# A change to a kernel

A Trainium2 kernel in Tile. Each change is traced through the code before it is run; then its result is given, and at the end why.

## The inputs

From the reference program:

~~~python
D_MODEL = 2048
BATCH = 1
SEQ = 256
DEPTH = 1
CHUNK = 64
HG_HEADS = 8
HG_DK = 128
HG_DV = 128
HG_WIDTH = HG_HEADS * HG_DV
AT_HEADS = 16
AT_DH = 64
AT_WIDTH = AT_HEADS * AT_DH
LEFT_CHUNKS = 8
BAND = (LEFT_CHUNKS + 1) * CHUNK
REL_CLIP = 256
N_REL = 2 * REL_CLIP + 1
D_FF = 4 * D_MODEL
N_BRANCH = 2
EPS = 1e-6
D_IN = 4 * HG_WIDTH + 3 * AT_WIDTH + N_BRANCH * D_MODEL
SPLIT_POINTS = (HG_WIDTH, 2 * HG_WIDTH, 3 * HG_WIDTH, 4 * HG_WIDTH,
                4 * HG_WIDTH + AT_WIDTH, 4 * HG_WIDTH + 2 * AT_WIDTH, 4 * HG_WIDTH + 3 * AT_WIDTH)
GRID_W = 64
GM_GROUPS = 8
GM_HEAD = 128
GM_WIDTH = GM_GROUPS * GM_HEAD
CHUNK_2 = 128
NA_HEADS = 16
NA_HEAD_DIM = 64
NA_WIDTH = NA_HEADS * NA_HEAD_DIM
NA_KR = 8
NA_KC = 16
IN_COLS = 2 * GM_WIDTH + 3 * NA_WIDTH + N_BRANCH * D_MODEL
D_FF_2 = 5504
CONV_W = 3
RMS_EPS = 1e-6
LN_EPS = 1e-5
NEG_INF = -1e30
_drawn_inputs = setup_inputs
def setup_inputs(seed=0):
    out = dict(first_inputs(seed))
    for name, value in second_inputs(seed + 1).items():
        if name != "x":
            out[name + "_2"] = value
    return out
def setup_inputs(seed=0):
    import zlib
    import numpy as np
    out = dict(_drawn_inputs(seed))
    spreads = {}
    factors = {'hg_norm_w': 6.794,
     'rel_bias': 5.947,
     'norm_mix_w': 4.459,
     'gm_ln_b_2': 8.0,
     'conv_b_2': 8.0,
     'norm_mlp_w': 8.0}
    for name, (base, spread) in spreads.items():
        noise = np.random.default_rng([zlib.crc32(name.encode()), seed]).standard_normal(out[name].shape)
        drawn = base * np.exp(spread * noise) if base else spread * noise
        out[name] = __import__('jax').numpy.asarray(drawn.astype(out[name].dtype))
    for name, factor in factors.items():
        out[name] = (out[name] * factor).astype(out[name].dtype)
    return out
~~~

## The kernel

This version passes the check below. Parts that the changes do not touch are left out, as marked.

~~~python
import numpy as np
from contextlib import ExitStack
import concourse.bass as bass
import concourse.tile as tile
from concourse import mybir
F32 = mybir.dt.float32
F32R = mybir.dt.float32r
U8 = mybir.dt.uint8
AF = mybir.ActivationFunctionType
ALU = mybir.AluOpType
AX = mybir.AxisListType
PSUM = bass.MemoryType.PSUM
P = 128
T = 256
D = 2048
KT = D // P
NFF1 = 8192 // P
NFF2 = 5504 // P
EPS = 1e-6
LN_EPS = 1e-5
NEG = -1e30
GATES_AHEAD = 2
WARM = 10
HALF = 1024
CHUNK = 8
FF2_CHUNKS = [8, 8, 8, 8, 7, 2, 2]
CV = {}
# ... lines 28 to 33 left out
CV_W = _at
class Half:
    def __init__(self, src, n, emit):
        self.src, self.n, self.emit = src, n, emit
class Builder:
    AHEAD = 3
    DMA_AHEAD = 6
    def __init__(self, ctx, tc, io):
        self.tc, self.nc, self.io = tc, tc.nc, io
        pool = lambda name, bufs, **k: ctx.enter_context(tc.tile_pool(name=name, bufs=bufs, **k))
# ... lines 44 to 60 left out
    def name(self, s):
        self.serial += 1
        return f"{s}_{self.serial}"
    def big(self, s, dt=F32, shape=(P, 8, T)):
        return self.big_p.tile(list(shape), dt, tag="big", name=self.name(s))
    def h4(self, s, shape):
        return self.h4_p.tile(list(shape), F32, tag="h4", name=self.name(s))
    def mid(self, s, shape=(P, 512)):
        return self.mid_p.tile(list(shape), F32, tag="mid", name=self.name(s))
    def t256(self, s):
        return self.t_p.tile([P, T], F32, tag="t", name=self.name(s))
    def col(self, s, n=2):
        return self.s_p.tile([P, n], F32, tag="s", name=self.name(s))
    def sm(self, s):
        return self.sm_p.tile([P, 512], F32, tag="sm", name=self.name(s))
    def cv(self, name, i=0):
        at, _ = CV[name]
        return self.cvec[:, at + i : at + i + 1]
    def parts(self, name, n):
        return [self.big_p.tile([P, 4, 2, T], F32R, tag="big", name=self.name(name)) for _ in range(n // 4)]
    def split(self, hi, lo, src, scale=None):
        nc = self.nc
        if scale is None:
            nc.scalar.activation(hi, src, AF.Copy)
            nc.vector.tensor_tensor(lo, src, hi.bitcast(F32), ALU.subtract)
        else:
            nc.scalar.activation(hi, src, AF.Copy, scale=scale)
            nc.vector.scalar_tensor_tensor(out=lo, in0=src, scalar=scale, in1=hi.bitcast(F32),
                                           op0=ALU.mult, op1=ALU.subtract)
    def split_x(self, tiles, m, src, scale=None, n=1):
        t, j = tiles[m // 4], m % 4
        if n == 1:
            self.split(t[:, j, 0, :], t[:, j, 1, :], src, scale)
        else:
            self.split(t[:, j : j + n, 0, :], t[:, j : j + n, 1, :], src, scale)
    def add(self, x):
        self.prog.append(x)
    def mm3(self, out, wh, wl, x, start, stop):
        nc = self.nc
        both = x.rearrange("p a t -> p (a t)")
        if stop:
            nc.tensor.matmul(out[:, :T], lhsT=wl, rhs=x[:, 0, :], start=False, stop=False)
            nc.tensor.matmul(out, lhsT=wh, rhs=both, start=start, stop=True)
        else:
            nc.tensor.matmul(out, lhsT=wh, rhs=both, start=start, stop=False)
            nc.tensor.matmul(out[:, :T], lhsT=wl, rhs=x[:, 0, :], start=False, stop=False)
    def unit_b(self, arr, u, x, evict, delay=1, small=False):
        box = {}
        def emit(i):
            def go(wh, wl):
                if i == 0:
                    box["ps"] = self.sm("mms") if small else self.mm_p.tile([P, 512], F32, tag="mm", name=self.name("mm"))
                ps = box["ps"]
                for j in range(8):
                    kt = 8 * i + j
                    w = slice(j * P, (j + 1) * P)
                    self.mm3(ps, wh[:, w], wl[:, w], x(kt), kt == 0, kt == 15)
                if i == 1:
                    self.later(delay, lambda: evict(ps))
            return go
        return [Half(arr[2 * u + i], HALF, emit(i)) for i in range(2)]
    def units(self, units, wave=0):
        for i in range(2):
            for u in units[:wave]:
                self.add(u[i])
        for u in units[wave:]:
            self.add(u[0])
            self.add(u[1])
    def group(self, srcs, n_k, x, evict, delay=1, small=False):
        box = {}
        def emit(i, n):
            def go(wh, wl):
                nc = self.nc
                if i == 0:
                    box["ps"] = [self.sm("mma") if small else self.mm_p.tile([P, 512], F32, tag="mm", name=self.name("mma"))
                                 for _ in range(2)]
                for j in range(n):
                    kt = 2 * i + j
                    xt = x(kt)
                    w = slice(j * 512, (j + 1) * 512)
                    for tt in range(2):
                        ps = box["ps"][tt]
                        ts = slice(tt * P, (tt + 1) * P)
                        nc.tensor.matmul(ps, lhsT=xt[:, 1, ts], rhs=wh[:, w], start=kt == 0, stop=False)
                        nc.tensor.matmul(ps, lhsT=xt[:, 0, ts], rhs=wh[:, w], start=False, stop=False)
                        nc.tensor.matmul(ps, lhsT=xt[:, 0, ts], rhs=wl[:, w], start=False, stop=kt == n_k - 1)
                if 2 * i + n == n_k:
                    self.later(delay, lambda: evict(box["ps"]))
            return go
        for i, src in enumerate(srcs):
            n = min(2, n_k - 2 * i)
            self.add(Half(src, n * 512, emit(i, n)))
    def to_features(self, z):
        out = []
        for half in range(2):
            ps = self.sm("tr")
            for j in range(2):
                for tt in range(2):
                    c = (2 * half + j) * P
                    self.nc.tensor.transpose(ps[:, j * T + tt * P : j * T + (tt + 1) * P], z[tt][:, c : c + P], self.ident)
            out.append(ps)
        return out
    def split_features(self, tiles, m, ps, scale=None):
        src = ps.rearrange("p (m t) -> p m t", m=2)
        if scale is not None:
            t = self.mid("sf")
            for j in range(2):
                self.nc.scalar.activation(t[:, j * T : (j + 1) * T], ps[:, j * T : (j + 1) * T], AF.Copy, scale=scale(m + j))
            src = t.rearrange("p (m t) -> p m t", m=2)
        self.split_x(tiles, m, src, n=2)
    def sum_squares(self, out, src):
        junk = self.mid("sq")
        self.nc.scalar.activation(junk, src, AF.Square, accum_out=out)
    def joined(self, ps, r=None):
        nc = self.nc
        t, z = self.t256("t"), self.t256("z")
        nc.scalar.activation(t, ps[:, T:], AF.Copy)
        nc.vector.tensor_tensor(z, ps[:, :T], t, ALU.add)
        if r is not None:
            nc.vector.tensor_tensor(z, z, r, ALU.mult)
        return z
    def later(self, ticks, fn):
        self.due.append((self.tick + ticks, fn))
    def start_bg(self, gen, period=1.0, phases=1):
        self.bgs.append([gen, period, -1.0, phases, False])
    def step_bg(self):
        for b in list(self.bgs):
            if b[2] >= 0 and b[2] // b[1] != (b[2] - 1) // b[1]:
                if next(b[0], self) is self:
                    self.bgs.remove(b)
                b[4] = b[3] == 2
            b[2] += 1
    def step_bg_second(self):
        for b in list(self.bgs):
            if b[4]:
                b[4] = False
                if next(b[0], self) is self:
                    self.bgs.remove(b)
    def drain_bg(self):
        while self.bgs:
            self.flush(self.tick + 1)
            for b in list(self.bgs):
                if next(b[0], self) is self:
                    self.bgs.remove(b)
    def flush(self, tick):
        self.active = [g for g in self.active if next(g, self) is not self]
        now = [fn for at, fn in self.due if at <= tick]
        self.due = [d for d in self.due if d[0] > tick]
        for fn in now:
            g = fn()
            if g is not None and next(g, self) is not self:
                self.active.append(g)
    def run(self):
        nc = self.nc
        halves = [x for x in self.prog if isinstance(x, Half)]
        raws, parts = {}, {}
        def dma(i, part=None):
            if i < len(halves):
                h = halves[i]
                if not part:
                    raws[i] = self.raw_p.tile([P, HALF], F32, tag="raw", name=self.name("raw"))
                s = slice(0, h.n) if part is None else slice(512 * part, 512 * part + 512)
                nc.sync.dma_start(raws[i][:, s], h.src[:, s])
        def prep(i, part=None):
            if i < len(halves):
                if not part:
                    wh = self.w_p.tile([P, HALF], F32R, tag="wh", name=self.name("wh"))
                    wl = self.w_p.tile([P, HALF], F32R, tag="wl", name=self.name("wl"))
                    parts[i] = (wh, wl)
                wh, wl = parts[i]
                s = slice(0, halves[i].n) if part is None else slice(512 * part, 512 * part + 512)
                self.split(wh[:, s], wl[:, s], raws[i][:, s])
                if part != 0:
                    raws.pop(i)
# ... lines 235 to 252 left out
    def square(self, src, scale=None):
        sq = self.t256("sq")
        self.nc.scalar.activation(sq, src, AF.Square, **({} if scale is None else {"scale": scale}))
        return sq
    def add_square(self, key, sq, first, engine=None):
        acc = self.st[key]
        if first:
            (engine or self.nc.gpsimd).tensor_copy(acc, sq)
        else:
            (engine or self.nc.gpsimd).tensor_tensor(acc, acc, sq, ALU.add)
    def new_acc(self, key):
        self.st[key] = self.r_p.tile([P, T], F32, tag="acc", name=self.name("acc"), bufs=2)
    def row(self, s):
        return self.r_p.tile([P, T], F32, tag="r", name=self.name(s))
    def over_features(self, acc):
        ps = self.sm("rs")
        self.nc.tensor.matmul(ps[:, :T], lhsT=self.ones, rhs=acc, start=True, stop=True)
        return ps
    def rsqrt_eps(self, out, src, scale, preload=True):
        if preload:
            self.nc.scalar.preload_act_table_set("natural_log_exp_and_others")
        self.nc.scalar.activation(out, src, AF.Ln, scale=scale, bias=self.eps)
        self.nc.scalar.activation(out, out, AF.Exp, scale=-0.5)
    def newton(self, y, x):
        nc = self.nc
        t = self.t256("nw")
        nc.vector.tensor_tensor(t, y, y, ALU.mult)
        nc.vector.scalar_tensor_tensor(out=t, in0=t, scalar=-0.5, in1=x, op0=ALU.mult, op1=ALU.mult)
        nc.vector.scalar_tensor_tensor(out=y, in0=t, scalar=1.5, in1=y, op0=ALU.add, op1=ALU.mult)
    def make_r(self, acc, preload=True):
        ps = self.over_features(acc)
        yield
        r, x = self.row("rstd"), self.t256("ms")
        self.rsqrt_eps(r, ps[:, :T], 1.0 / D, preload)
        self.nc.vector.tensor_scalar(x, ps[:, :T], 1.0 / D, EPS, ALU.mult, ALU.add)
        self.newton(r, x)
        self.st["R"] = r
    def rows_to_cols(self, r):
        nc = self.nc
        ps = self.sm("rc")
        for tt in range(2):
            nc.tensor.matmul(ps[:, tt : tt + 1], lhsT=r[0:1, tt * P : (tt + 1) * P], rhs=self.ones[0:1, 0:1],
                             start=True, stop=True)
        yield
        c = self.r_p.tile([P, 2], F32, tag="rc", name=self.name("rcol"), bufs=2)
        nc.vector.tensor_copy(c, ps[:, 0:2])
        self.st["rc"] = c
    def rsqrt_cols(self, y, x, preload=True):
        nc = self.nc
        self.rsqrt_eps(y, x, 1.0, preload)
        nc.vector.tensor_scalar(x, x, EPS, None, ALU.add)
        t = self.col("nw", x.shape[-1])
        nc.vector.tensor_tensor(t, y, y, ALU.mult)
        nc.vector.scalar_tensor_tensor(out=t, in0=t, scalar=-0.5, in1=x, op0=ALU.mult, op1=ALU.mult)
        nc.vector.scalar_tensor_tensor(out=y, in0=t, scalar=1.5, in1=y, op0=ALU.add, op1=ALU.mult)
    def mean_square(self, ss):
        x = self.col("ms")
        self.nc.vector.tensor_reduce(out=x, in_=ss, op=ALU.add, axis=AX.X)
        self.nc.vector.tensor_scalar(x, x, 1.0 / D, None, ALU.mult)
        return x
    def cols_to_row(self, c):
        nc = self.nc
        diag, ps = self.t256("diag"), self.sm("row")
        for tt in range(2):
            s = slice(tt * P, (tt + 1) * P)
            nc.vector.tensor_scalar(diag[:, s], self.ident, c[:, tt : tt + 1], None, ALU.mult)
        yield
        nc.tensor.matmul(ps[:, :T], lhsT=self.ones, rhs=diag, start=True, stop=True)
        yield
        r = self.row("R")
        nc.vector.tensor_copy(r, ps[:, :T])
        self.st["R"] = r
    def begin(self, dma, prep):
        nc, io, st = self.nc, self.io, self.st
        const = lambda name, shape, dt=F32: self.const.tile(shape, dt, name=name)
        self.cvec = const("cvec", [P, CV_W])
        self.ones = const("ones", [P, P])
        self.eps = const("eps", [P, 1])
        self.ident = const("ident", [P, P])
        self.masks = const("masks", [P, 6, P], U8)
# ... lines 333 to 338 left out
        part = lambda a, at, n: a[at // 8][:, at % 8 : at % 8 + n, :]
        def load(a, n, engine=nc.sync):
            engine.dma_start(part(x, a, n), io["xT"][:, a : a + n, :])
        def scaled(a, n):
            for kt in range(a, a + n):
                nc.scalar.activation(part(xg, kt, 1), part(x, kt, 1), AF.Copy, scale=self.cv("norm_mix_w", kt))
        def split_scaled(kt):
            hi, lo = (st["x"][kt // 4][:, kt % 4, i, :] for i in range(2))
            src, g = x[kt // 8][:, kt % 8, :], self.cv("norm_mix_w", kt)
            nc.vector.tensor_scalar(hi, src, g, None, ALU.mult)
            nc.vector.scalar_tensor_tensor(out=lo, in0=src, scalar=g, in1=hi.bitcast(F32), op0=ALU.mult, op1=ALU.subtract)
        def split(a, n):
            hi, lo = (st["x"][a // 4][:, a % 4 : a % 4 + n, i, :] for i in range(2))
            nc.vector.tensor_copy(hi, part(xg, a, n))
            nc.vector.tensor_tensor(lo, part(xg, a, n), hi.bitcast(F32), ALU.subtract)
# ... lines 354 to 384 left out
        sq = [self.big("xsq") for _ in range(2)]
        a = [part(sq, 4 * q, 4).rearrange("p k t -> p (k t)") for q in range(4)]
        def squares():
# ... lines 388 to 391 left out
            for q in range(4):
                nc.scalar.activation(part(sq, 4 * q, 4), part(x, 4 * q, 4), AF.Square)
                if q:
                    nc.vector.tensor_tensor(a[0], a[0], a[q], ALU.add)
# ... lines 396 to 400 left out
            yield
            nc.gpsimd.tensor_copy(self.masks, m)
            nc.gpsimd.memset(self.scan, 1.0)
            nc.gpsimd.memset(self.scan[:, 0:1], 0.0)
            nc.gpsimd.memset(self.scan[:, P : P + 1], 0.0)
        self.active.append(squares())
    def x_of(self, key):
        st = self.st
        return lambda kt: st[key][kt // 4][:, kt % 4]
    def ev(self, key, h, scale=None):
        nc, st = self.nc, self.st
        def go(ps):
            if h == 0:
                st[key] = self.big(key)
            out = st[key][:, h, :]
            t = self.t256("t")
            nc.scalar.activation(t, ps[:, T:], AF.Copy)
            nc.vector.tensor_tensor(t, ps[:, :T], t, ALU.add)
            if scale is None:
                nc.vector.tensor_tensor(out, t, st["R"], ALU.mult)
            else:
                nc.vector.scalar_tensor_tensor(out=out, in0=t, scalar=scale, in1=st["R"], op0=ALU.mult, op1=ALU.mult)
        return go
    def ev_a(self, key, n):
        nc, st = self.nc, self.st
        def go(ps):
            if n == 0:
                st[key] = self.big(key, shape=(P, 2, 1024))
            for tt in range(2):
                nc.vector.tensor_scalar(st[key][:, tt, n * 512 : (n + 1) * 512], ps[tt], st["rc"][:, tt : tt + 1], None, ALU.mult)
        return go
    def set(self, key):
        self.add(lambda: self.st.__setitem__(key, True))
    def first(self):
        nc, io, st = self.nc, self.io, self.st
        w = io["w_in"]
        x = self.x_of("x")
        def chain():
            yield from self.make_r(st.pop("acc"))
            yield
            yield from self.rows_to_cols(st["R"])
        b = lambda key, name, h, scale=None, delay=1: self.unit_b(w[key], h, x, self.ev(name, h, scale), delay)
        self.add(lambda: self.later(6, chain))
        self.units([self.unit_b(w["hf"], h, x, self.ev("zf", h), max(1, 3 - h), h in (4, 5)) for h in range(8)], wave=6)
        self.add(lambda: self.start_bg(self.hg_gate()))
        self.units([b("hq", "zq", h) for h in range(8)])
        self.add(lambda: self.start_bg(self.hg_scores(), 2))
        for n in range(2):
            self.group([w["hi"][8 * n + i] for i in range(8)], KT, x, self.ev_a("hv", n))
        self.units([b("hg", "zg", h) for h in range(8)])
        self.set("hg_in")
        self.units([b("aq", "aq", h, 0.125) for h in range(8)])
        self.units([b("ak", "ak", h) for h in range(8)])
        for n in range(2):
            self.group([w["av"][8 * n + i] for i in range(8)], KT, x, self.ev_a("av", n))
        self.add(lambda: self.start_bg(self.attention(P), 1.4, 2))
        self.merge(w["ga"], w["gb"], io["w_br"], x)
        self.out_proj(io["w_out"], io["xt"], "norm_mlp_w")
        self.ffn1()
    def hg_gate(self):
        nc, st = self.nc, self.st
        yield
        l0, l1 = self.cvec[:, CV["lb0"][0] : CV["lb0"][0] + 8], self.cvec[:, CV["lb1"][0] : CV["lb1"][0] + 8]
        mx, e0, e1 = self.col("mx", 8), self.col("e0", 8), self.col("e1", 8)
        lb = self.const.tile([P, 8], F32, name="lb")
        omlb = self.const.tile([P, 8], F32, name="omlb")
        nc.vector.tensor_tensor(mx, l0, l1, ALU.max)
        nc.vector.tensor_tensor(e0, l0, mx, ALU.subtract)
# ... lines 469 to 479 left out
        for h in range(8):
            nc.vector.tensor_scalar(zf[:, h, :], zf[:, h, :], omlb[:, h : h + 1], lb[:, h : h + 1], ALU.mult, ALU.add)
            if h == 3:
                yield
        kk = st["kk"] = self.big("kk")
        yield
        nc.vector.tensor_scalar(kk, zf, -1.0, 1.0, ALU.mult, ALU.add)
        nc.scalar.activation(zf, zf, AF.Ln)
        b = st["b"] = self.big("b")
        yield
        yield
# ... lines 491 to 494 left out
    def hg_scores(self):
        nc, st = self.nc, self.st
        yield
        zq = st.pop("zq")
        q = st["q"] = self.big("q")
        for i in range(2):
            nc.scalar.activation(q[:, 4 * i : 4 * i + 4, :], zq[:, 4 * i : 4 * i + 4, :], AF.Sigmoid)
        yield
        for i in range(2):
            s = slice(4 * i, 4 * i + 4)
            nc.vector.scalar_tensor_tensor(out=q[:, s, :].rearrange("p h t -> p (h t)"), in0=zq[:, s, :].rearrange("p h t -> p (h t)"),
                                           scalar=float(P) ** -0.5, in1=q[:, s, :].rearrange("p h t -> p (h t)"), op0=ALU.mult, op1=ALU.mult)
            yield
        kk, b = st["kk"], st["b"]
        sc0 = st["sc0"] = self.big("sc0")
        sc1 = st["sc1"] = self.big("sc1", shape=(P, 8, P))
        nc.gpsimd.memset(sc0[:, :, 0:P], 0.0)
        nc.gpsimd.memset(sc1, 0.0)
        def prepare(B, g):
            hs = slice(4 * g, 4 * g + 4)
# ... lines 515 to 527 left out
        def scale(pre):
            e, ev_, kv, qv = pre
            nc.vector.tensor_tensor(ev_[:, :, 0, :], ev_[:, :, 0, :], kv[:, :, 0, :], ALU.mult)
            nc.vector.tensor_tensor(ev_[:, :, 1, :], ev_[:, :, 1, :], qv[:, :, 1, :], ALU.mult)
        def products(B, g, e):
            if B == P:
                ps = self.sm("sc")
                for hh in range(4):
                    nc.tensor.matmul(ps[:, hh * P : (hh + 1) * P], lhsT=e[:, hh, 0:P], rhs=e[:, hh, P:T], start=True, stop=True)
                return [ps]
            out = []
            for tt in range(2):
                ps = self.sm("sc")
                ts = slice(tt * P, (tt + 1) * P)
                for hh in range(4):
                    if B >= 32:
                        for o in range(0, P, 2 * B):
                            at = tt * P + o
                            nc.tensor.matmul(ps[o : o + B, hh * P + o + B : hh * P + o + 2 * B], lhsT=e[:, hh, at : at + B],
                                             rhs=e[:, hh, at + B : at + 2 * B], start=True, stop=True)
                        continue
                    if B == 0:
                        lhs, rhs = kk[:, 4 * g + hh, ts], q[:, 4 * g + hh, ts]
                    else:
                        lhs = rhs = e[:, hh, ts]
                    nc.tensor.matmul(ps[:, hh * P : (hh + 1) * P], lhsT=lhs, rhs=rhs, start=True, stop=True)
                out.append(ps)
            return out
        def place(B, g, pss):
            hs = slice(4 * g, 4 * g + 4)
            v = [ps.rearrange("p (h t) -> p h t", h=4) for ps in pss]
            if B == P:
                nc.scalar.activation(sc0[:, hs, P:T], v[0], AF.Copy)
                return
            for tt in range(2):
                dst = (sc0[:, hs, 0:P], sc1[:, hs, :])[tt]
                if B >= 32:
                    for o in range(0, P, 2 * B):
                        nc.scalar.activation(dst[o : o + B, :, o + B : o + 2 * B], v[tt][o : o + B, :, o + B : o + 2 * B], AF.Copy)
                else:
                    li = {16: 0, 8: 1, 4: 2, 2: 3, 1: 4, 0: 5}[B]
                    mask = self.masks[:, li : li + 1, :].to_broadcast([P, 4, P])
                    nc.vector.copy_predicated(dst, mask, v[tt])
        jobs = [(B, g) for B in (128, 64, 32, 16, 8, 4, 2, 1, 0) for g in range(2)]
        pre, pss = {}, {}
        for i in range(len(jobs) + 3):
            if 0 <= i - 2 < len(jobs):
                B, g = jobs[i - 2]
                pss[i - 2] = products(B, g, pre[i - 2][0] if B else None)
            if 0 <= i - 1 < len(jobs) and jobs[i - 1][0]:
                scale(pre[i - 1])
            if 0 <= i - 2 < len(jobs):
                B, g = jobs[i - 2]
                place(B, g, pss.pop(i - 2))
                pre.pop(i - 2, None)
            if i < len(jobs) and jobs[i][0]:
                pre[i] = prepare(*jobs[i])
            yield
        for key in ("kk", "b", "q"):
            st.pop(key)
        while "hg_in" not in st:
            yield
        yield
        zg, hv = st.pop("zg"), st.pop("hv")
        sg = self.big("sg")
        nc.scalar.activation(sg, zg, AF.Sigmoid)
        o = self.big("o")
        sqs = {}
        for h in range(9):
            if h < 8:
                ps = self.sm("o")
                nc.tensor.matmul(ps[:, :T], lhsT=hv[:, 0, h * P : (h + 1) * P], rhs=sc0[:, h, :], start=True, stop=False)
                nc.tensor.matmul(ps[:, P:T], lhsT=hv[:, 1, h * P : (h + 1) * P], rhs=sc1[:, h, :], start=False, stop=True)
            if h > 0:
                ps2 = self.sm("ss")
                nc.tensor.matmul(ps2[:, :T], lhsT=self.ones, rhs=sqs.pop(h - 1), start=True, stop=True)
            if h < 8:
                sq = sqs[h] = self.t256("osq")
                nc.scalar.activation(sq, ps[:, :T], AF.Square)
                nc.vector.tensor_copy(o[:, h, :], ps[:, :T])
            if h > 0:
                r = self.t256("or")
                self.rsqrt_eps(r, ps2[:, :T], 1.0 / P, h == 1)
                nc.vector.scalar_tensor_tensor(out=o[:, h - 1, :], in0=o[:, h - 1, :], scalar=self.cv("hg_norm_w"), in1=r,
                                               op0=ALU.mult, op1=ALU.mult)
            yield
        st.pop("sc0"), st.pop("sc1")
        ya = st["ya"] = self.parts("ya", 8)
        for i in range(4):
            s = slice(2 * i, 2 * i + 2)
            nc.vector.tensor_tensor(sg[:, s, :], sg[:, s, :], zg[:, s, :], ALU.mult)
            yield
            nc.vector.tensor_tensor(o[:, s, :], o[:, s, :], sg[:, s, :], ALU.mult)
            self.split_x(ya, 2 * i, o[:, s, :], n=2)
            yield
    def attention(self, n0):
        nc, st = self.nc, self.st
        aq, ak, av, bias = st.pop("aq"), st.pop("ak"), st.pop("av"), self.io["bias1" if n0 == P else "bias2"]
        yb = st["yb"] = self.parts("yb", 8)
        W = n0 + T
        sl = (slice(0, n0), slice(n0, W))
        n1 = W - T
        blocks = ((0, 0), (1, 0), (1, 1)) if n0 == P else ((0, 0), (1, 0), (0, 1), (1, 1))
        biases, scores, probs, pts, out = {}, {}, {}, {}, {}
        def load(h):
            if h < 16:
                b = biases[h] = self.mid("bias")
                nc.sync.dma_start(b[:, :W], bias[h])
        n = lambda tt: sl[tt].stop - sl[tt].start
        load(0)
        load(1)
        yield
        yield
        for i in range(16 + 4):
            if i < 16 and i % 2 == 0:
                pss = [self.sm("s") for _ in range(2)]
                for tt in range(2):
                    for off, ps in zip((0, 64), pss):
                        nc.tensor.matmul(ps[:, sl[tt]], lhsT=aq[off : off + 64, i // 2, tt * P : (tt + 1) * P],
                                         rhs=ak[off : off + 64, i // 2, 0 : n(tt)], start=True, stop=True)
            if i < 16:
                ps = pss[i % 2]
            if 0 <= i - 2 < 16:
                p = probs.pop(i - 2)
                pst = self.sm("pt")
                for c, (tt, sb) in enumerate(blocks):
                    at = sl[tt].start + sb * P
                    nc.tensor.transpose(pst[:, c * P : (c + 1) * P], p[:, at : at + P], self.ident)
            two = [h for h in (i - 4, i - 3) if 0 <= h < 16] if i % 2 == 0 else []
            if two:
                po = self.sm("po")
                for kb, c in ((0, slice(0, T)), (1, slice(T - n1, T))):
                    for h in two:
                        off = 64 * (h % 2)
                        nc.tensor.matmul(po[off : off + 64, c], lhsT=av[:, kb, h * 64 : (h + 1) * 64],
                                         rhs=pts[h][:, (0, T)[kb] : (T, W)[kb]], start=kb == 0, stop=kb == 1)
            yield
            load(i + 2)
            if 0 <= i - 2 < 16:
                pt = pts[i - 2] = self.mid("pts")
                nc.scalar.activation(pt[:, :W], pst[:, :W], AF.Copy)
            if 0 <= i - 1 < 16:
                s, nm = scores.pop(i - 1)
                den = self.col("den")
                for tt in range(2):
                    nc.scalar.activation(s[:, sl[tt]], s[:, sl[tt]], AF.Exp, scale=-1.0, bias=nm[:, tt : tt + 1], accum_out=den[:, tt : tt + 1])
            if i < 16:
                b = biases.pop(i)
                t, nm2 = self.mid("sc"), self.col("nm")
                for tt in range(2):
                    nc.vector.tensor_tensor_reduce(out=t[:, sl[tt]], in0=ps[:, sl[tt]], in1=b[:, sl[tt]], op0=ALU.add, op1=ALU.min,
                                                   scale=-1.0, scalar=3.0e38, accum_out=nm2[:, tt : tt + 1])
                scores[i] = (t, nm2)
            if two:
                pts.pop(i - 4), pts.pop(i - 3)
                self.split_x(yb, (i - 4) // 2, po[:, :T])
            if 0 <= i - 1 < 16:
                nc.vector.reciprocal(den, den)
# ... lines 686 to 690 left out
        nc, st = self.nc, self.st
        g = {}
        def ev_raw(key, n):
            def go(ps):
                if n == 0:
                    st[key] = self.big(key, shape=(P, 2, 1024))
                for tt in range(2):
                    nc.scalar.activation(st[key][:, tt, n * 512 : (n + 1) * 512], ps[tt], AF.Copy, scale=st["rc"][:, tt : tt + 1])
            return go
        def ev_gate(key, n):
            def go(ps):
                g[key, n] = [self.mid("g") for _ in range(2)]
                for tt in range(2):
                    nc.scalar.activation(g[key, n][tt], ps[tt], AF.Sigmoid, scale=st["rc"][:, tt : tt + 1])
            return go
        def sigmoid(n):
            def go():
                for key in ("ga", "gb"):
                    z = st[key][:, :, n * 512 : (n + 1) * 512]
                    nc.scalar.activation(z, z, AF.Sigmoid)
                    g[key, n] = [z[:, tt, :] for tt in range(2)]
            return go
        def begin():
            self.drain_bg()
            st["m"] = self.parts("m", KT)
# ... lines 716 to 747 left out
        nc, st = self.nc, self.st
        def begin():
            for k in ("ga", "gb", "R", "rc", "x", "u"):
                st.pop(k, None)
            h = st["h"] = [self.big("h", shape=(P, D)) for _ in range(2)]
            for q in range(2):
                for tt in range(2):
                    nc.sync.dma_start(h[tt][:, q * 1024 : (q + 1) * 1024], resid[:, tt, q * 1024 : (q + 1) * 1024])
            st["u"] = self.parts("u", KT)
            st["ss"] = self.new_sums()
        def ev_out(n):
            def go(ps):
                s = slice(n * 512, (n + 1) * 512)
                h = [st["h"][tt][:, s] for tt in range(2)]
                for tt in range(2):
                    nc.vector.tensor_tensor(h[tt], ps[tt], h[tt], ALU.add)
                for tt in range(2):
                    self.sum_squares(st["ss"][:, tt, n : n + 1], h[tt])
                yield
                trs = self.to_features(h)
                yield
                for half in range(2):
                    self.split_features(st["u"], 4 * n + 2 * half, trs[half], lambda m: self.cv(gname, m))
# ... lines 771 to 774 left out
    def new_sums(self):
        return self.s_p.tile([P, 2, 4], F32, tag="ss", name=self.name("ss"), bufs=2)
    def new_r(self):
        x, y = self.mean_square(self.st.pop("ss")), self.col("rs")
        self.rsqrt_cols(y, x)
        yield
        yield from self.cols_to_row(y)
    def add_down(self, n, finish=None):
        nc, st = self.nc, self.st
        def go(ps):
            s = slice(n * 512, (n + 1) * 512)
            h = [st["h"][tt][:, s] for tt in range(2)]
            for tt in range(2):
                nc.vector.tensor_tensor(h[tt], ps[tt], h[tt], ALU.add)
            if finish is not None:
                yield from finish(n, h)
        return go
    def load_nf(self, name):
        def go():
            self.st["nf"] = self.big("nf", shape=(P, D))
            self.nc.sync.dma_start(self.st["nf"], self.io[name].partition_broadcast(P))
        return go
    def ffn1(self):
        nc, st, io = self.nc, self.st, self.io
        n_c = NFF1 // CHUNK
        acts = {}
        def ev_up(c, i):
            def go(ps):
                if i == 0:
                    acts[c] = self.parts("a", CHUNK)
                z = self.joined(ps, st["R"])
                a = self.t256("a")
                nc.vector.scalar_tensor_tensor(out=a, in0=z, scalar=0.0, in1=z, op0=ALU.max, op1=ALU.mult)
                yield
                self.split_x(acts[c], i, a)
            return go
        def up(c):
            self.units([self.unit_b(io["w_up"], c * CHUNK + i, self.x_of("u"), ev_up(c, i), 1 if c else max(1, 3 - i))
                        for i in range(CHUNK)], wave=0 if c else 4)
# ... lines 814 to 828 left out
        def down(c):
            if c == n_c - 1:
                self.add(self.load_nf("norm_final_w"))
            x = lambda kt: acts[c][kt // 4][:, kt % 4]
            for n in range(4):
                at = (4 * c + n) * (CHUNK // 2)
                self.group([io["w_down"][at + i] for i in range(CHUNK // 2)], CHUNK, x,
                           self.add_down(n, finish if c == n_c - 1 else None))
            self.add(lambda: acts.pop(c - 1, None))
        def begin():
            st.pop("m")
            self.later(3, self.new_r)
            self.g12 = self.const.tile([P, KT], F32, name="g12")
            a, b = CV["norm_final_w"][0], CV["norm_mix_2"][0]
            nc.vector.tensor_tensor(self.g12, self.cvec[:, a : a + KT], self.cvec[:, b : b + KT], ALU.mult)
# ... lines 844 to 851 left out
    def second(self):
        nc, io, st = self.nc, self.io, self.st
        w = io["w_in_2"]
        st2 = {}
        def chain():
# ... lines 857 to 860 left out
            xb, rb, c = self.mean_square(st.pop("ss2")), self.col("rb"), self.r_p.tile([P, 2], F32, tag="rc", name=self.name("rcol"), bufs=2)
# ... lines 862 to 875 left out
        def begin():
            st["x"] = st["u"]
            self.later(3, chain)
# ... lines 879 to 893 left out
    def ev_v(self, n):
        nc, st = self.nc, self.st
        def go(ps):
            if n == 0:
                st["gv"] = self.big("gv", shape=(P, 2, 1024))
            for tt in range(2):
                nc.scalar.activation(st["gv"][:, tt, n * 512 : (n + 1) * 512], ps[tt], AF.Gelu_apprx_tanh, scale=st["rc"][:, tt : tt + 1])
        return go
    def gmlp(self):
        nc, st, io = self.nc, self.st, self.io
# ... lines 904 to 910 left out
        stats = self.s_p.tile([P, 2, 2, 6], F32, tag="bn", name="bn", bufs=1)
        mv = self.s_p.tile([P, 2, 2], F32, tag="mv", name="mv", bufs=1)
        yield
        for tt in range(2):
# ... lines 915 to 922 left out
        for tt in range(2):
# ... lines 924 to 930 left out
        ya = st["ya"] = self.parts("ya", 8)
# ... lines 932 to 950 left out
    def ffn2(self):
        nc, st, io = self.nc, self.st, self.io
# ... lines 953 to 979 left out
        def up(c):
            us = []
            for i in range(sizes[c]):
                for part in range(2):
                    us.append(self.unit_b(io["w_up_2"], 2 * (starts[c] + i) + part, self.x_of("u"), ev_up(c, i, part),
                                          1 if c else max(1, 3 - len(us))))
            self.units(us, wave=0 if c else 4)
        kept = {}
        def ending(n, x):
            def products(tt, nn):
                ps = (self.sm("mms") if tt else self.mm_p.tile([P, 512], F32, tag="mm", name=self.name("mme")))
                wh, wl = kept[nn]
                for kt in range(2):
                    w, ts = slice(kt * 512, kt * 512 + 512), slice(tt * P, (tt + 1) * P)
                    nc.tensor.matmul(ps, lhsT=x(kt)[:, 1, ts], rhs=wh[:, w], start=kt == 0, stop=False)
                    nc.tensor.matmul(ps, lhsT=x(kt)[:, 0, ts], rhs=wh[:, w], start=False, stop=False)
                    nc.tensor.matmul(ps, lhsT=x(kt)[:, 0, ts], rhs=wl[:, w], start=False, stop=kt == 1)
                self.later(0, lambda: finish(tt, nn, ps))
            def go(wh, wl):
                kept[n] = (wh, wl)
                products(0, n)
                if n == 3:
                    for nn in range(4):
                        products(1, nn)
            return go
        def finish(tt, n, ps):
# ... lines 1006 to 1017 left out
            nc.vector.tensor_reduce(out=x, in_=st["ss"][:, tt, :], op=ALU.add, axis=AX.X)
# ... lines 1019 to 1021 left out
            for half, engine in ((2, nc.sync), (0, nc.scalar), (3, nc.sync), (1, nc.sync)):
                c = slice(512 * half, 512 * half + 512)
                if half < 2:
                    nc.scalar.activation(z[:, c], z[:, c], AF.Copy, scale=r)
                else:
                    nc.vector.scalar_tensor_tensor(out=z[:, c], in0=z[:, c], scalar=r, in1=st["nf"][:, c], op0=ALU.mult, op1=ALU.mult)
                engine.dma_start(io["out"][:, tt, c], z[:, c])
        def down(c):
            if c == n_c - 1:
                self.add(self.load_nf("norm_final_2"))
            n_k = sizes[c]
            x = lambda kt: acts[c][kt // 4][:, kt % 4]
            for n in range(4):
                pairs = n_k // 2
                at = 4 * sum(k // 2 for k in sizes[:c]) + n * pairs
                srcs = [io["w_down_2"][at + i] for i in range(pairs)]
                if n_k % 2:
                    srcs.append(io["w_down_2_odd"][n])
                if c < n_c - 1:
                    self.group(srcs, n_k, x, self.add_down(n), small=bool(n % 2))
                else:
                    self.add(Half(srcs[0], HALF, ending(n, x)))
            self.add(lambda: acts.pop(c - 1, None))
        def begin():
            st.pop("m")
            self.later(3, self.new_r)
# ... lines 1048 to 1053 left out
    def build(self):
        self.st = {}
        with self.tc.manual_schedule():
            self.x1 = self.tc.dram_tile([P, 2, D], F32, name="x1_dram")
            self.first()
            self.second()
            self.run()
def _b16(w):
    k, n = w.shape
    return np.ascontiguousarray(w.reshape(2, 8, P, n // P, P).transpose(3, 0, 2, 1, 4)).reshape(2 * (n // P), P, HALF)
def _a(w):
    k, n = w.shape
    a = w.reshape(k // 256, 2, P, n // 512, 512).transpose(3, 0, 2, 1, 4)
    return np.ascontiguousarray(a).reshape(-1, P, HALF)
def _branch(wa, wb):
    a = np.stack([_a(w).reshape(4, 4, P, HALF) for w in (wa, wb)], axis=1)
    return np.ascontiguousarray(a).reshape(32, P, HALF)
def _down(w, sizes):
    out, k = [], 0
    for n in sizes:
        out.append(_a(w[k * P : (k + n - n % 2) * P]))
        k += n
    return np.ascontiguousarray(np.concatenate(out))
def _cols(v):
    return np.ascontiguousarray(np.asarray(v).reshape(-1, P).T)
def _layout(i):
    f = lambda n: np.asarray(i[n])
    a = {}
    a["xT"] = np.ascontiguousarray(f("x")[0].T.reshape(KT, P, T).transpose(1, 0, 2))
    a["xt"] = np.ascontiguousarray(f("x")[0].reshape(2, P, D).transpose(1, 0, 2))
    a["norm_final_w"], a["norm_final_2"] = np.ascontiguousarray(f("norm_final_w")), np.ascontiguousarray(f("norm_final_2"))
    w = f("w_in")[0]
    c = lambda k: w[:, k * 1024 : (k + 1) * 1024]
    a["w_in.hq"], a["w_in.hf"], a["w_in.hi"], a["w_in.hg"] = _b16(c(0)), _b16(c(1)), _a(c(2)), _b16(c(3))
    a["w_in.aq"], a["w_in.ak"], a["w_in.av"] = _b16(c(4)), _b16(c(5)), _a(c(6))
    a["w_in.ga"], a["w_in.gb"] = _a(w[:, 7168:9216]), _a(w[:, 9216:11264])
    a["w_br"] = _branch(f("w_branch_a")[0], f("w_branch_b")[0])
    a["w_out"] = _a(f("w_out")[0])
    a["w_up"] = _b16(f("w_up")[0])
    a["w_down"] = _down(f("w_down")[0], [CHUNK] * (NFF1 // CHUNK))
    w = f("w_in_2")[0]
    a["w_in_2.u"], a["w_in_2.v"] = _b16(c(0)), _a(c(1))
    a["w_in_2.q"], a["w_in_2.k"], a["w_in_2.av"] = _b16(c(2)), _b16(c(3)), _a(c(4))
    a["w_in_2.ga"], a["w_in_2.gb"] = _a(w[:, 5120:7168]), _a(w[:, 7168:9216])
    wb = f("w_branch_2")[0]
    a["w_br_2"] = _branch(wb[:1024], wb[1024:])
    a["w_out_2"] = _a(f("w_out_2")[0])
    w = f("w_up_2")[0]
    w = w.reshape(D, 2, NFF2, P).transpose(0, 2, 1, 3).reshape(D, 2 * NFF2 * P)
    a["w_up_2"] = _b16(w)
    w = f("w_down_2")[0]
    a["w_down_2"] = _down(w, FF2_CHUNKS)
    odd = np.cumsum(FF2_CHUNKS)[[n % 2 for n in FF2_CHUNKS].index(1)] * P
    a["w_down_2_odd"] = np.ascontiguousarray(w[odd - P : odd].reshape(P, 4, 512).transpose(1, 0, 2))
    lb = f("lb_logits")
    parts = {
        "norm_mix_w": _cols(f("norm_mix_w")[0]), "norm_mlp_w": _cols(f("norm_mlp_w")[0]), "norm_final_w": _cols(f("norm_final_w")),
        "hg_norm_w": _cols(f("hg_norm_w")[0]), "lb0": _cols(lb[0]), "lb1": _cols(lb[1]),
        "norm_mix_2": _cols(f("norm_mix_2")[0]), "norm_ffn_2": _cols(f("norm_ffn_2")[0]),
        "conv_k_2": _cols(f("conv_k_2")[0]), "conv_b_2": _cols(f("conv_b_2")[0]),
    }
    a["cvec"] = np.ascontiguousarray(np.concatenate([parts[n] for n in CV], axis=1))
    rb = f("rel_bias")[0]
    t = np.arange(T)
    idx = np.clip(t[:, None] - t[None, :], -256, 256) + 256
    seen = (t[None, :] // 64) <= (t[:, None] // 64)
    full = np.where(seen[None], rb[:, idx], np.float32(NEG))
    a["bias1"] = np.ascontiguousarray(np.concatenate([full[:, :P, :P], full[:, P:, :]], axis=2))
    rpb = f("na_rpb_2")[0]
    row, col = t // 64, t % 64
    start = np.clip(col - 8, 0, 48)
    inw = (col[None, :] >= start[:, None]) & (col[None, :] < start[:, None] + 16)
    dr = row[None, :] - row[:, None] + 7
    dc = np.clip(col[None, :] - col[:, None], -15, 15) + 15
    full = np.where(inw[None], rpb[:, dr, dc], np.float32(NEG))
    a["bias2"] = np.ascontiguousarray(np.concatenate([full[:, :P, :], full[:, P:, :]], axis=2))
    a["ln_g"], a["ln_b"] = np.ascontiguousarray(f("gm_ln_g_2")[0]), np.ascontiguousarray(f("gm_ln_b_2")[0])
    a["w_s"] = np.ascontiguousarray(f("gm_w_s_2")[0].transpose(2, 0, 1))
    a["b_s"] = np.ascontiguousarray(f("gm_b_s_2")[0].reshape(-1))
    a["ident"] = np.eye(P, dtype=np.float32)
    s = np.arange(P)
    ms = []
    for b in (16, 8, 4, 2, 1):
        same = (s[:, None] // (2 * b)) == (s[None, :] // (2 * b))
        ms.append(same & ((s[:, None] // b) % 2 == 0) & ((s[None, :] // b) % 2 == 1))
    ms.append(s[:, None] == s[None, :])
    a["masks"] = np.ascontiguousarray(np.stack(ms, axis=1).astype(np.float32))
    return a
def kernel(**inputs):
    import concourse.bacc as bacc
    from concourse.bass_utils import run_bass_kernel_spmd
    arrays = {f"in_{k.replace('.', '_')}": v for k, v in _layout(inputs).items()}
    nc = bacc.Bacc("TRN2", target_bir_lowering=False, num_devices=1)
    io = {}
    for k in _LAYOUT_KEYS:
        a = arrays[f"in_{k.replace('.', '_')}"]
        ap = nc.dram_tensor(f"in_{k.replace('.', '_')}", a.shape, mybir.dt.from_np(a.dtype), kind="ExternalInput").ap()
        base, _, sub = k.partition(".")
        if sub:
            io.setdefault(base, {})[sub] = ap
        else:
            io[base] = ap
    io["out"] = nc.dram_tensor("out", (P, 2, D), F32, kind="ExternalOutput").ap()
    with tile.TileContext(nc) as tc, ExitStack() as ctx:
        Builder(ctx, tc, io).build()
    r = run_bass_kernel_spmd(nc, [arrays], core_ids=[0])
    out = r.results[0]["out"]
    return np.ascontiguousarray(out.transpose(1, 0, 2)).reshape(1, T, D)
_LAYOUT_KEYS = [
    "xT", "xt", "norm_final_w", "norm_final_2", "w_in.hq", "w_in.hf", "w_in.hi", "w_in.hg", "w_in.aq", "w_in.ak", "w_in.av", "w_in.ga", "w_in.gb", "w_br", "w_out",
    "w_up", "w_down", "w_in_2.u", "w_in_2.v", "w_in_2.q", "w_in_2.k", "w_in_2.av", "w_in_2.ga", "w_in_2.gb", "w_br_2",
    "w_out_2", "w_up_2", "w_down_2", "w_down_2_odd", "cvec", "bias1", "bias2", "ln_g", "ln_b", "w_s", "b_s", "ident", "masks",
]
~~~

## The check

Each version is built for the chip and then run in the instruction-level simulator with its race detector on. The run must end, and the outputs must be finite and agree with the reference within bounds. A version can fail by a data race, a semaphore race, a deadlock, NaN or inf, wrong values, a read of memory that it has not written, or a refusal by the build. The simulator fills memory that was never written with NaN and refuses most reads of bytes that still belong to an earlier tile. Tile gives a tile its slot at its first write; tiles of one tag take their slots in the order in which the code first writes them, while other ready work may be reordered; a deadlock over slots is found when the kernel is built. The race detector takes semaphore waits and drains, with what follows from them, as order. Queue order serves between TensorE's matmuls and transposes, except in the row-tile case below; on another engine it does not order a compute instruction's write after an earlier compute instruction's read, whatever the distance. It also counts as data races, when nothing orders them, two engines on one PSUM bank and 32-partition quadrant, reads included; two matmuls from different row tiles of one tiling mode into one bank and quadrant; and two Pool instructions in which different Q7 cores both read or both write the same 16 partitions, the cores being counted from each operand's start partition. A wait on an engine's compute instruction covers its earlier compute instructions. Most reads of SBUF or PSUM bytes last written under another tensor's name are refused, padding included.

## Change 1, to the kernel above

~~~diff
--- before.py
+++ after.py
@@ -447,7 +447,8 @@
         self.add(lambda: self.start_bg(self.hg_scores(), 2))
         for n in range(2):
             self.group([w["hi"][8 * n + i] for i in range(8)], KT, x, self.ev_a("hv", n))
-        self.units([b("hg", "zg", h) for h in range(8)])
+        for n in range(2):
+            self.group([w["hg"][8 * n + i] for i in range(8)], KT, x, self.ev_a("zg", n))
         self.set("hg_in")
         self.units([b("aq", "aq", h, 0.125) for h in range(8)])
         self.units([b("ak", "ak", h) for h in range(8)])
@@ -589,37 +590,50 @@
             yield
         yield
         zg, hv = st.pop("zg"), st.pop("hv")
-        sg = self.big("sg")
+        wb = self.t256("wb")
+        nc.sync.dma_start(wb[:, :P], self.io["hg_w"].partition_broadcast(P))
+        sg = self.big("sg", shape=(P, 2, 1024))
         nc.scalar.activation(sg, zg, AF.Sigmoid)
-        o = self.big("o")
-        sqs = {}
-        for h in range(9):
-            if h < 8:
-                ps = self.sm("o")
-                nc.tensor.matmul(ps[:, :T], lhsT=hv[:, 0, h * P : (h + 1) * P], rhs=sc0[:, h, :], start=True, stop=False)
-                nc.tensor.matmul(ps[:, P:T], lhsT=hv[:, 1, h * P : (h + 1) * P], rhs=sc1[:, h, :], start=False, stop=True)
-            if h > 0:
-                ps2 = self.sm("ss")
-                nc.tensor.matmul(ps2[:, :T], lhsT=self.ones, rhs=sqs.pop(h - 1), start=True, stop=True)
-            if h < 8:
-                sq = sqs[h] = self.t256("osq")
-                nc.scalar.activation(sq, ps[:, :T], AF.Square)
-                nc.vector.tensor_copy(o[:, h, :], ps[:, :T])
-            if h > 0:
-                r = self.t256("or")
-                self.rsqrt_eps(r, ps2[:, :T], 1.0 / P, h == 1)
-                nc.vector.scalar_tensor_tensor(out=o[:, h - 1, :], in0=o[:, h - 1, :], scalar=self.cv("hg_norm_w"), in1=r,
-                                               op0=ALU.mult, op1=ALU.mult)
-            yield
+        yield
+        for tt in range(2):
+            nc.vector.tensor_tensor(sg[:, tt, :], sg[:, tt, :], zg[:, tt, :], ALU.mult)
+            v = sg[:, tt, :].rearrange("p (h d) -> p h d", h=8)
+            nc.vector.tensor_tensor(v, v, wb[:, :P].rearrange("p (h d) -> p h d", h=1).to_broadcast([P, 8, P]), ALU.mult)
+            yield
+        by_head = lambda a: a.rearrange("p (h d) -> p h d", h=4)
+        def products(g, tt):
+            ps = self.sm("o")
+            for hh in range(4):
+                h = 4 * g + hh
+                c, d = slice(hh * P, (hh + 1) * P), slice(h * P, (h + 1) * P)
+                nc.tensor.matmul(ps[:, c], lhsT=sc0[:, h, tt * P : (tt + 1) * P], rhs=hv[:, 0, d], start=True, stop=tt == 0)
+                if tt:
+                    nc.tensor.matmul(ps[:, c], lhsT=sc1[:, h, :], rhs=hv[:, 1, d], start=False, stop=True)
+            return ps
+        def gated(g, tt, ps):
+            sq, ss, r = self.mid("osq"), self.col("oss", 4), self.col("or", 4)
+            nc.scalar.activation(sq, ps, AF.Square)
+            nc.vector.tensor_reduce(out=ss, in_=by_head(sq), op=ALU.add, axis=AX.X)
+            self.rsqrt_eps(r, ss, 1.0 / P, True)
+            o = self.mid("o")
+            nc.vector.tensor_tensor(o, ps, sg[:, tt, g * 512 : (g + 1) * 512], ALU.mult)
+            nc.vector.tensor_tensor(by_head(o), by_head(o), r.rearrange("p (h d) -> p h d", d=1).to_broadcast([P, 4, P]), ALU.mult)
+            return o
+        for g in range(2):
+            ps0 = products(g, 0)
+            yield
+            z = [gated(g, 0, ps0)]
+            ps1 = products(g, 1)
+            yield
+            z.append(gated(g, 1, ps1))
+            yield
+            trs = self.to_features(z)
+            yield
+            if g == 0:
+                ya = st["ya"] = self.parts("ya", 8)
+            for half in range(2):
+                self.split_features(ya, 4 * g + 2 * half, trs[half])
         st.pop("sc0"), st.pop("sc1")
-        ya = st["ya"] = self.parts("ya", 8)
-        for i in range(4):
-            s = slice(2 * i, 2 * i + 2)
-            nc.vector.tensor_tensor(sg[:, s, :], sg[:, s, :], zg[:, s, :], ALU.mult)
-            yield
-            nc.vector.tensor_tensor(o[:, s, :], o[:, s, :], sg[:, s, :], ALU.mult)
-            self.split_x(ya, 2 * i, o[:, s, :], n=2)
-            yield
     def attention(self, n0):
         nc, st = self.nc, self.st
         aq, ak, av, bias = st.pop("aq"), st.pop("ak"), st.pop("av"), self.io["bias1" if n0 == P else "bias2"]
@@ -1084,7 +1098,7 @@
     a["norm_final_w"], a["norm_final_2"] = np.ascontiguousarray(f("norm_final_w")), np.ascontiguousarray(f("norm_final_2"))
     w = f("w_in")[0]
     c = lambda k: w[:, k * 1024 : (k + 1) * 1024]
-    a["w_in.hq"], a["w_in.hf"], a["w_in.hi"], a["w_in.hg"] = _b16(c(0)), _b16(c(1)), _a(c(2)), _b16(c(3))
+    a["w_in.hq"], a["w_in.hf"], a["w_in.hi"], a["w_in.hg"] = _b16(c(0)), _b16(c(1)), _a(c(2)), _a(c(3))
     a["w_in.aq"], a["w_in.ak"], a["w_in.av"] = _b16(c(4)), _b16(c(5)), _a(c(6))
     a["w_in.ga"], a["w_in.gb"] = _a(w[:, 7168:9216]), _a(w[:, 9216:11264])
     a["w_br"] = _branch(f("w_branch_a")[0], f("w_branch_b")[0])
@@ -1127,6 +1141,7 @@
     dc = np.clip(col[None, :] - col[:, None], -15, 15) + 15
     full = np.where(inw[None], rpb[:, dr, dc], np.float32(NEG))
     a["bias2"] = np.ascontiguousarray(np.concatenate([full[:, :P, :], full[:, P:, :]], axis=2))
+    a["hg_w"] = np.ascontiguousarray(f("hg_norm_w")[0])
     a["ln_g"], a["ln_b"] = np.ascontiguousarray(f("gm_ln_g_2")[0]), np.ascontiguousarray(f("gm_ln_b_2")[0])
     a["w_s"] = np.ascontiguousarray(f("gm_w_s_2")[0].transpose(2, 0, 1))
     a["b_s"] = np.ascontiguousarray(f("gm_b_s_2")[0].reshape(-1))
@@ -1162,5 +1177,5 @@
 _LAYOUT_KEYS = [
     "xT", "xt", "norm_final_w", "norm_final_2", "w_in.hq", "w_in.hf", "w_in.hi", "w_in.hg", "w_in.aq", "w_in.ak", "w_in.av", "w_in.ga", "w_in.gb", "w_br", "w_out",
     "w_up", "w_down", "w_in_2.u", "w_in_2.v", "w_in_2.q", "w_in_2.k", "w_in_2.av", "w_in_2.ga", "w_in_2.gb", "w_br_2",
-    "w_out_2", "w_up_2", "w_down_2", "w_down_2_odd", "cvec", "bias1", "bias2", "ln_g", "ln_b", "w_s", "b_s", "ident", "masks",
+    "w_out_2", "w_up_2", "w_down_2", "w_down_2_odd", "cvec", "bias1", "bias2", "hg_w", "ln_g", "ln_b", "w_s", "b_s", "ident", "masks",
 ]
~~~

### Trace

**Step 1. Hunks.**
- `first`: the `hg` projection changes from eight `unit_b` units to two `group` calls evicted by `ev_a("zg", n)`. This touches two `mm` tiles per group and one `big` tile of shape (P, 2, 1024).
- `hg_scores` tail: a new `wb` tile (tag `t`) is filled by DMA from `io["hg_w"]`, and `sg` becomes token-major. The per-head loop is replaced by `products`, `gated`, `to_features` and `split_features`. Tags touched are `sm` (PSUM), `mid`, `s` and `big`. `o` as a `big` tile, `sqs`, `ps2` and the old final loop go.
- `_layout`: `w_in.hg` goes through `_a`, and a new array `hg_w` is added.
- `_LAYOUT_KEYS`: `hg_w` is added.

**Step 2. Do weight layout and index agree?**
`_a` on a 2048×1024 block gives `w.reshape(8, 2, P, 2, 512)` transposed to (2, 8, P, 2, 512), then (16, P, 1024). `group` takes `w["hg"][8 * n + i]`, i = 0..7, n = 0..1, so indices 0..15. Half i holds kt = 2i and 2i+1 in column slices `j * 512`. The last half has 2·7+2 = 16 = `n_k`, so `evict` is queued there. The layout fits.

**Step 3. What is zg now?**
`ev_a` at n = 0 creates `st["zg"]`, and each n writes columns n·512..n·512+511 for both tt, scaled by `st["rc"]`. Two trips write all 2048 elements per partition. The old `ev` multiplied by `st["R"]`, the same rstd laid along the free axis. `rows_to_cols` transposes exactly that row, and `hv` already consumes `rc` one group earlier, so it exists. `set("hg_in")` comes after the last half, and the last evict is due one tick later. The generator takes one more `yield` after seeing the key, at period 2. By count, `zg` is popped at its 27th step, about tick 53 from the start of `hi`, while the evict falls near tick 32. Closed.

**Step 4. Who writes wb?**
`nc.sync.dma_start(wb[:, :P], self.io["hg_w"].partition_broadcast(P))` fills 128 of 256 columns, and every read is `wb[:, :P]`. `hg_w` is `f("hg_norm_w")[0]`. The old code applied `self.cv("hg_norm_w")`, one column of 128 features, to every head, so it has 128 elements. The key has no dot, so `io["hg_w"]` is an AP of the same form as `norm_final_w`. The unread half is never touched.

Could `wb` deadlock tag `t`? It lives from step 27 to step 29, about four ticks, while the `ak` evictions write about two `t` tiles. The slot count is in the partly unseen `__init__`. The removed block cost two `t` tiles per step, one of them live across a yield. `ev_up` elsewhere holds `a` across a yield beside `t` and `z`. Nothing printed makes two intervening tiles too many.

**Step 5. Gate arithmetic.**
`sg = sigmoid(zg)`, then `sg * zg`, then `v * wb`, with `wb` viewed [P,1,128] and broadcast to [P,8,128]. `v` is the in-place view [P,8,128] of 1024 columns. This is silu(g)·w with the weight indexed by the feature within the head, as required. All operands are SBUF from partition 0.

**Step 6. The products and the accumulate bits.**
The old form was lhsT = `hv[s, dv]`, rhs = `sc0[s, t]`, giving [dv, t]. The new form swaps operands and gives [t, dv].
- g=0, tt=0: four matmuls, columns 0..511 in steps of 128, each `start=True, stop=True`.
- g=0, tt=1, hh=0: `sc0[:, 0, 128:256]` with start, then `sc1[:, 0, :]` with `hv[:, 1, 0:128]`, no start. Then hh=1 starts.
- g=1, tt=1, hh=3: h = 7, columns 384..511, `hv` columns 896..1023.

Does the start of hh=1 harm hh=0 in the same bank? The Trainium skill's PSUM page says a first matmul clears the bits of the whole bank × quadrants but not the data. Group hh=0 has already had both its matmuls, and TensorE writes land in issue order, so no open group is cut. The output is 512 fp32, one bank. `sc1` contributes only to t ≥ 128, which matches the old `ps[:, P:T]`.

**Step 7. gated.**
Square reads `ps` on ScalarE into a [P,512] `mid`. `tensor_reduce` over [P,4,128] gives `ss` [P,4], fully written. `rsqrt_eps(r, ss, 1/128)` is Ln then Exp, written before use, with the same scale, eps and lack of Newton step as before. The preload per call precedes Ln.

`o = ps * sg[:, tt, g*512:...]` has one PSUM input, which VectorE allows. Then `r` as [P,4,1] is broadcast to [P,4,128]. Tokens are partitions, so the per-head sum runs along the free axis. ScalarE and VectorE both read `ps`; Tile serializes same-bank accesses of two engines within a tensor. No conflict remains.

Rebinding `products` inside the generator: the earlier function is called only in the jobs loop, finished before the new `def` executes.

**Step 8. Transpose back.**
`to_features(z)` takes z = [o for tt 0, o for tt 1], each [P,512]. Tile `half`, j, tt: columns c = (2·half + j)·128 go to `ps[:, j*256 + tt*128 ...]`. Feature block 4g + 2half + j is the head, and `split_features(ya, 4 * g + 2 * half, ...)` writes that block and the next. m runs over 0, 2, 4, 6, so tile m//4 with j = 0 or 2 covers every block, both hi and lo. `lo` takes PSUM `src` and SBUF `hi`, one PSUM input.

**Step 9. PSUM and mid slots.**
`ps0` is read before `products(g, 1)` writes `ps1`. `trs` holds two `sm` tiles across one yield and is read before the next g's products. Two is what the scoring jobs with `pss` already hold. `mid` holds at most o0, osq and o1 at once; attention keeps more, and starts after `av`.

**Step 10. Big slots, the tightest question.**
Could `ya`, now allocated while `sc0`, `sc1` and `hv` still live, run short?
- New peak (step 34, about tick 67): x 4, aq, ak, sc0, sc1, hv, sg, ya 2 = 12. `zg` died at step 29.
- Old peak (`o` first written at step 27): x 4, aq, ak, sc0, sc1, hv, zg, sg, o = 12.

`av` comes near tick 72. By then `sc0`, `sc1` and `hv` had their last reads at step 35 (tick 69) and `sg` at step 36 (tick 71), leaving x 4, aq, ak, ya 2 and av. The old count, once zg, sg, o, ya 2 and av were all held, was also 12. If `av` came a little earlier than counted, its first write would need a slot before step 35, a 13th. About three ticks of margin stand in the count, though `run` is partly left out. The shape (P,2,1024) is the same 8 KiB.

**Step 11. Completion of ya.**
`merge`'s `begin` calls `self.drain_bg()` first, so the last `split_features` is issued before the branch matmuls. The generator ends near tick 75, earlier than the old tail.

**Step 12. Weighing.**
No fault was followed to a failure. The riskiest new access is `ya`'s first write while `sc0`, `sc1` and `hv` live. It is closed by the equal count of 12 and by `zg` ending with the `sg` multiply. The shared-bank accumulation is closed by `start=False, stop=True` preceding the next head's start. The remaining doubt is the unseen `t` slot count and the tick alignment. The forecast is that the version passes.

Verdict before the run: it passes the check (chance of passing: 86 in 100).

### Result

The version passed the check. It also gave the right result on a Trainium2 chip.

## Why change 1 passed

A near version deadlocked:

~~~text
DeadlockException: Deadlock detected!
Tile pt_572_3297 (needed by I-3298, InstMatmult from kernel.py::664) is waiting for a slot of tag 'sm' of pool 'sm' (bufs=4); all of that tag's slots are held by s_570_3291, s_571_3292, tr_565_3263, tr_566_3268.
If the tiles on a line above must be live at the same time, raise bufs= for their tag or give some of them another tag.
  line 1167, in kernel: with tile.TileContext(nc) as tc, ExitStack() as ctx:
~~~

From that version to this one:

~~~diff
--- before.py
+++ after.py
@@ -598,33 +598,38 @@
         for tt in range(2):
             nc.vector.tensor_tensor(sg[:, tt, :], sg[:, tt, :], zg[:, tt, :], ALU.mult)
-            yield
             v = sg[:, tt, :].rearrange("p (h d) -> p h d", h=8)
             nc.vector.tensor_tensor(v, v, wb[:, :P].rearrange("p (h d) -> p h d", h=1).to_broadcast([P, 8, P]), ALU.mult)
             yield
-        ya = st["ya"] = self.parts("ya", 8)
         by_head = lambda a: a.rearrange("p (h d) -> p h d", h=4)
+        def products(g, tt):
+            ps = self.sm("o")
+            for hh in range(4):
+                h = 4 * g + hh
+                c, d = slice(hh * P, (hh + 1) * P), slice(h * P, (h + 1) * P)
+                nc.tensor.matmul(ps[:, c], lhsT=sc0[:, h, tt * P : (tt + 1) * P], rhs=hv[:, 0, d], start=True, stop=tt == 0)
+                if tt:
+                    nc.tensor.matmul(ps[:, c], lhsT=sc1[:, h, :], rhs=hv[:, 1, d], start=False, stop=True)
+            return ps
+        def gated(g, tt, ps):
+            sq, ss, r = self.mid("osq"), self.col("oss", 4), self.col("or", 4)
+            nc.scalar.activation(sq, ps, AF.Square)
+            nc.vector.tensor_reduce(out=ss, in_=by_head(sq), op=ALU.add, axis=AX.X)
+            self.rsqrt_eps(r, ss, 1.0 / P, True)
+            o = self.mid("o")
+            nc.vector.tensor_tensor(o, ps, sg[:, tt, g * 512 : (g + 1) * 512], ALU.mult)
+            nc.vector.tensor_tensor(by_head(o), by_head(o), r.rearrange("p (h d) -> p h d", d=1).to_broadcast([P, 4, P]), ALU.mult)
+            return o
         for g in range(2):
-            z = []
-            for tt in range(2):
-                ps = self.sm("o")
-                for hh in range(4):
-                    h = 4 * g + hh
-                    c, d = slice(hh * P, (hh + 1) * P), slice(h * P, (h + 1) * P)
-                    nc.tensor.matmul(ps[:, c], lhsT=sc0[:, h, tt * P : (tt + 1) * P], rhs=hv[:, 0, d], start=True, stop=tt == 0)
-                    if tt:
-                        nc.tensor.matmul(ps[:, c], lhsT=sc1[:, h, :], rhs=hv[:, 1, d], start=False, stop=True)
-                yield
-                sq, ss, r = self.mid("osq"), self.col("oss", 4), self.col("or", 4)
-                nc.scalar.activation(sq, ps, AF.Square)
-                nc.vector.tensor_reduce(out=ss, in_=by_head(sq), op=ALU.add, axis=AX.X)
-                self.rsqrt_eps(r, ss, 1.0 / P, True)
-                o = self.mid("o")
-                nc.vector.tensor_tensor(o, ps, sg[:, tt, g * 512 : (g + 1) * 512], ALU.mult)
-                yield
-                nc.vector.tensor_tensor(by_head(o), by_head(o), r.rearrange("p (h d) -> p h d", d=1).to_broadcast([P, 4, P]), ALU.mult)
-                z.append(o)
+            ps0 = products(g, 0)
+            yield
+            z = [gated(g, 0, ps0)]
+            ps1 = products(g, 1)
+            yield
+            z.append(gated(g, 1, ps1))
             yield
             trs = self.to_features(z)
             yield
+            if g == 0:
+                ya = st["ya"] = self.parts("ya", 8)
             for half in range(2):
                 self.split_features(ya, 4 * g + 2 * half, trs[half])
~~~

The tightest place is tag `sm`, with four slots. `trs = self.to_features(z)` holds two `sm` tiles across a `yield`. `attention` takes two `s` tiles, then `pt` from i = 2 on. Together that is five.

The passing version keeps them apart by step count. Step 27 writes `sg`. After its yield, the gate takes two yields and each `g` four, so the second `trs` is written at step 37 and read at step 38. At period 2 that is about ticks 73 and 75. `attention` starts after 16 halves each of hi, hg, aq, ak and av, near tick 80.

The near version had four gate yields and six per `g`: second `trs` at step 43, `split_features` at step 44, about ticks 85 and 87. At period 1.4, i = 2 of `attention` falls about tick 86, between them. The message shows exactly this: `pt_572_3297` waits while `s_570_3291`, `s_571_3292`, `tr_565_3263` and `tr_566_3268` hold the slots. The tick alignment is likely, since `run` is partly left out.

The deciding lines are the dropped yields, six steps in all: two in the gate, and four before the multiply by `r`, where `gated` now runs without a break. The rule comes from the message: all four slots were held. The replaced tail also ran to step 44, but its last `sm` use was at step 35.

The trace in hindsight. The forecast was right. Step 11 comes nearest to the decisive fact: "near tick 75" recounts to step 38, tick 75, and `attention` starts about tick 80.

Step 10 miscounts the new peak: at step 34 only the first `ya` tile is written, since blocks 4 to 7 reach the second at step 38, so the count there is 11 and an early `av` would be a 12th. The "equal count of 12" in step 12 repeats the error. Step 9 leaves a gap: it counts two `trs` in `sm` but never adds the two `s` tiles and `pt` of `attention`. Step 12 therefore ranks the `big` slots first, where the near version's run shows `sm` as the tight tag.

Recounted: the `big` peak of the tail is 12 in the old code and 11 in the new, with `av` about tick 72.

Steps 4, 10 and 11 rest partly on the left-out `__init__` and `run`. The result settles the doubts about `t` slots and `big` slots for this build.

To carry over. When a background generator is rewritten to hold PSUM tiles across a `yield`, count its steps to the end and the start tick of the next generator on the same tag, then add both sets of tiles against `bufs`.
